# A change to a kernel

A Trainium2 kernel in Tile. Each change is traced through the code before it is run; then its result is given, and at the end why.

## The inputs

From the reference program:

~~~python
D_MODEL = 2048
BATCH = 1
SEQ = 512
DEPTH = 1
HEAD_DIM = 64
A_Q_HEADS = 12
A_KV_HEADS = 4
A_GROUP = A_Q_HEADS // A_KV_HEADS
WINDOW = 128
BLOCK = 128
B_HEADS = 12
C_HEADS = 4
C_HEAD_DIM = 128
MEM_TOKENS = 256
N_BRANCHES = 3
A_WIDTH = A_Q_HEADS * HEAD_DIM
A_KV_WIDTH = A_KV_HEADS * HEAD_DIM
B_WIDTH = B_HEADS * HEAD_DIM
C_WIDTH = C_HEADS * C_HEAD_DIM
EPS = 1e-6
NEG = -1e30
IN_SIZES = (A_WIDTH, A_KV_WIDTH, A_KV_WIDTH, A_WIDTH,
            B_WIDTH, B_WIDTH, B_WIDTH, B_WIDTH, B_HEADS,
            C_WIDTH, C_WIDTH,
            N_BRANCHES * D_MODEL)
IN_WIDTH = sum(IN_SIZES)
IN_OFFSETS = tuple(int(o) for o in np.cumsum(IN_SIZES)[:-1])
kernel_name = "hybrid_swa_fox_memory_gated_block"
_drawn_inputs = setup_inputs
def setup_inputs(seed: int = 0) -> dict:
    key = jax.random.key(seed)
    ks = jax.random.split(key, 20)
    f32 = jnp.float32
    nrm = lambda k, shape: jax.random.normal(k, shape, f32)
    return {
        "x": nrm(ks[0], (BATCH, SEQ, D_MODEL)),
        "mem": nrm(ks[1], (BATCH, MEM_TOKENS, D_MODEL)),
        "norm_gain": 1.0 + 0.02 * nrm(ks[2], (DEPTH, D_MODEL)),
        "mem_norm_gain": 1.0 + 0.02 * nrm(ks[3], (DEPTH, D_MODEL)),
        "w_in": nrm(ks[4], (DEPTH, D_MODEL, IN_WIDTH)) * D_MODEL ** -0.5,
        "b_forget": 3.0 + 0.5 * nrm(ks[5], (DEPTH, B_HEADS)),
        "q_gain_a": 1.0 + 0.02 * nrm(ks[6], (DEPTH, HEAD_DIM)),
        "k_gain_a": 1.0 + 0.02 * nrm(ks[7], (DEPTH, HEAD_DIM)),
        "sinks_a": 0.5 * nrm(ks[8], (DEPTH, A_Q_HEADS)),
        "q_gain_b": 1.0 + 0.02 * nrm(ks[9], (DEPTH, HEAD_DIM)),
        "k_gain_b": 1.0 + 0.02 * nrm(ks[10], (DEPTH, HEAD_DIM)),
        "q_gain_c": 1.0 + 0.02 * nrm(ks[11], (DEPTH, C_HEAD_DIM)),
        "k_gain_c": 1.0 + 0.02 * nrm(ks[12], (DEPTH, C_HEAD_DIM)),
        "w_mem_kv": nrm(ks[13], (DEPTH, D_MODEL, 2 * C_WIDTH)) * D_MODEL ** -0.5,
        "w_branch_a": nrm(ks[14], (DEPTH, A_WIDTH, D_MODEL)) * A_WIDTH ** -0.5,
        "w_branch_b": nrm(ks[15], (DEPTH, B_WIDTH, D_MODEL)) * B_WIDTH ** -0.5,
        "w_branch_c": nrm(ks[16], (DEPTH, C_WIDTH, D_MODEL)) * C_WIDTH ** -0.5,
        "w_out": nrm(ks[17], (DEPTH, D_MODEL, D_MODEL)) * D_MODEL ** -0.5,
    }
def setup_inputs(seed=0):
    import zlib
    import numpy as np
    out = dict(_drawn_inputs(seed))
    spreads = {}
    factors = {'norm_gain': 8.0,
     'mem_norm_gain': 8.0,
     'b_forget': 2.972,
     'q_gain_a': 8.0,
     'k_gain_a': 8.0,
     'sinks_a': 200.0,
     'q_gain_b': 8.0,
     'k_gain_b': 8.0,
     'q_gain_c': 8.0,
     'k_gain_c': 8.0}
    for name, (base, spread) in spreads.items():
        noise = np.random.default_rng([zlib.crc32(name.encode()), seed]).standard_normal(out[name].shape)
        drawn = base * np.exp(spread * noise) if base else spread * noise
        out[name] = __import__('jax').numpy.asarray(drawn.astype(out[name].dtype))
    for name, factor in factors.items():
        out[name] = (out[name] * factor).astype(out[name].dtype)
    return out
~~~

## The kernel

This version passes the check below.

~~~python
import heapq
import itertools
from contextlib import ExitStack
import numpy as np
import concourse.bass as bass
import concourse.tile as tile
from concourse import mybir
from concourse._compat import with_exitstack
from concourse.masks import make_identity
F32 = mybir.dt.float32
F32R = mybir.dt.float32r
AF = mybir.ActivationFunctionType
ALU = mybir.AluOpType
AX = mybir.AxisListType
PSUM = bass.MemoryType.PSUM
P = 128
D = 2048
S = 512
M = 256
KT = D // P
NT = S // P
EPS = 1e-6
NEG = -1e30
QA, KA, VA, ZA = 0, 768, 1024, 1280
QB, KB, VB, ZB, FB = 2048, 2816, 3584, 4352, 5120
QC, ZC, GATE = 5132, 5644, 6156
UK = 2
BOFF = (0, 512, 1024, 896)
BASES_B = (15, 24, 37, 47, 58, 71)
BASES_A = (12, 17.5, 23, 37.5, 43, 48.5, 54, 69, 74, 79, 84, 89)
BASES_C = (12, 22, 38, 48)
@with_exitstack
def tile_hybrid_block(ctx, tc, xT, x, memT, mem, ng, mng, w_in, b_forget, gqa, gka, sinks, gqb, gkb, gqc, gkc,
                      w_mem, w_a, w_b, w_c, w_out, relm, out):
    nc = tc.nc
    ve, ac, po, pe, sy = nc.vector, nc.scalar, nc.gpsimd, nc.tensor, nc.sync
    cp = ctx.enter_context(tc.tile_pool(name="cp", bufs=1))
    wp = ctx.enter_context(tc.tile_pool(name="wp", bufs=2))
    ps = ctx.enter_context(tc.tile_pool(name="ps", bufs=1, space=PSUM))
    def f32(ap):
        return ap.bitcast(F32)
    ident = cp.tile([P, P], F32, name="ident")
    make_identity(nc, ident)
    ngt = cp.tile([P, KT], F32, name="ngt")
    mngt = cp.tile([P, KT], F32, name="mngt")
    ac.dma_start(out=ngt, in_=ng)
    gains = {}
    mhalf = cp.tile([P, 32], F32, name="mhalf")
    po.memset(mhalf, -0.5)
    rstdb = cp.tile([P, S], F32, name="rstdb")
    warm = cp.tile([P, 32], F32, name="warm")
    ac.activation(warm, mhalf, AF.Exp)
    def late_constants():
        sy.dma_start(out=mngt, in_=mng)
        sy.dma_start(out=bfor, in_=b_forget.partition_broadcast(P))
        sy.dma_start(out=nsink, in_=sinks.partition_broadcast(P))
        later(20, lambda: po.tensor_scalar(nsink, nsink, -1.0, None, op0=ALU.mult))
        sy.dma_start(out=relt, in_=relm)
        for name, g, d in (("qa", gqa, 64), ("ka", gka, 64), ("qb", gqb, 64), ("kb", gkb, 64), ("qc", gqc, 128), ("kc", gkc, 128)):
            t = cp.tile([P, 1], F32, name=f"g_{name}")
            for o in range(0, P, d):
                sy.dma_start(out=t[o:o + d, :], in_=g)
            if name[0] == "q":
                t2 = cp.tile([P, 1], F32, name=f"gs_{name}")
                later(20, lambda t=t, t2=t2, d=d: ve.tensor_scalar(t2, t, float(np.float32(d) ** np.float32(-0.5)), None,
                                                                   op0=ALU.mult))
                t = t2
            gains[name] = t
    nsink = cp.tile([P, 12], F32, name="nsink")
    bfor = cp.tile([P, 12], F32, name="bfor")
    relt = cp.tile([P, 256], F32, name="relt")
    rstd = cp.tile([P, NT], F32, name="rstd")
    rstd2 = cp.tile([P, NT], F32, name="rstd2")
    mrstd = cp.tile([P, 2], F32, name="mrstd")
    cq = cp.tile([P, NT, 12], F32, name="cq")
    cdram = nc.dram_tensor("c_rows", (12, S), F32, kind="Internal").ap()
    ah = [cp.tile([P, UK, S], F32R, name=f"ah{i}", tag=f"ah{i}") for i in range(KT // UK)]
    al = [cp.tile([P, UK, S], F32R, name=f"al{i}", tag=f"al{i}") for i in range(KT // UK)]
    ys = {"B": cp.tile([P, 6, S], F32, name="ysB"), "A": cp.tile([P, 6, S], F32, name="ysA"),
          "C": cp.tile([P, 4, S], F32, name="ysC")}
    cnt = [0]
    agenda, seq = [], itertools.count()
    clock = [0.0]
    def at_slot(t, f):
        heapq.heappush(agenda, (t, next(seq), f))
    def later(dt, f):
        at_slot(clock[0] + dt, f)
    def tick():
        clock[0] += 0.5
        while agenda and agenda[0][0] <= clock[0]:
            heapq.heappop(agenda)[2]()
        for c in list(chains):
            c.advance()
    def flush():
        assert not chains
        while agenda:
            heapq.heappop(agenda)[2]()
    chains = []
    free = {"T": 2, "P": 2, "PT": 1, "Q": 3, "KH": 3, "KL": 2, "bias": 2, "cb": 2}
    def release(*names):
        for n in names:
            free[n] += 1
    class Chain:
        def __init__(self, base, steps):
            self.base = base
            self.steps = list(steps)
            chains.append(self)
        def advance(self):
            while self.steps and self.base + self.steps[0][0] <= clock[0]:
                o, takes, f = self.steps[0]
                if any(free[n] < takes.count(n) for n in takes):
                    self.base = clock[0] + 0.5 - o
                    return
                for n in takes:
                    free[n] -= 1
                self.steps.pop(0)
                f()
            if not self.steps:
                chains.remove(self)
    def weights(r0, segs, rows):
        cnt[0] += 1
        if not rows and cnt[0] % 2:
            raw = at.p.tile([P, 2, 512], F32, tag="cb", bufs=2, name=f"raw{cnt[0]}")
        else:
            raw = wp.tile([P, 2, 512], F32, tag="raw", name=f"raw{cnt[0]}")
        n = 0
        for w, c0, cn in segs:
            if rows:
                src = w[r0:r0 + 2 * P, c0:c0 + cn].rearrange("(k p) n -> p k n", p=P)
            else:
                src = w[r0:r0 + P, c0:c0 + 2 * cn].rearrange("p (k n) -> p k n", n=cn)
            sy.dma_start(out=raw[:, :, n:n + cn], in_=src)
            n += cn
        res = []
        for i in range(2):
            hi = wp.tile([P, 512], F32R, tag="whi", bufs=4, name=f"whi{cnt[0]}_{i}")
            lo = wp.tile([P, 512], F32R, tag="wlo", bufs=4, name=f"wlo{cnt[0]}_{i}")
            ac.copy(hi[:, :n], raw[:, i, :n])
            def low(i=i, hi=hi, lo=lo):
                ve.tensor_sub(lo[:, :n], raw[:, i, :n], f32(hi[:, :n]))
            if cnt[0] < 2:
                low()
            else:
                later(0.5 + 0.5 * i, low)
            res.append((hi, lo, n))
        return res
    def psum_pj(name):
        return ps.tile([P, 512], F32, tag="pj", bufs=4, name=name)
    class Stream:
        def __init__(self):
            self.units = []
            self.next_load = 0
            self.loaded = {}
        def add(self, name, segs, kind, act, nkt, evac, pre=None):
            banks = {}
            nu = nkt if kind == "mem" else nkt // UK
            for u in range(nu):
                self.units.append((name, segs, kind, act, evac, pre, u, nu, banks))
        def load(self, i):
            while self.next_load <= min(i, len(self.units) - 1):
                j = self.next_load
                name, segs, kind, act, evac, pre, u, nu, banks = self.units[j]
                if pre is not None and kind != "mem":
                    pre(u)
                if j == 0:
                    self.loaded[j] = first_unit(segs)
                elif kind == "mem":
                    self.loaded[j] = weights(u * P, segs, False)
                    pre(u)
                else:
                    self.loaded[j] = weights(u * UK * P, segs, True)
                self.next_load += 1
        def run(self, i):
            self.load(i + 1)
            name, segs, kind, act, evac, pre, u, nu, banks = self.units[i]
            ws = self.loaded.pop(i)
            xh, xl = act(u)
            last = u == nu - 1
            if kind == "mem":
                work = [(2 * c + t, c, 0, t) for c in range(2) for t in range(2)]
            elif last:
                work = [(b, k, k, b) for b in range(4) for k in range(UK)]
            else:
                work = [(b, k, k, b) for k in range(UK) for b in range(4)]
            todo = {}
            for b, w, k, t in work:
                todo[b] = todo.get(b, 0) + 3
                if u == 0 and b not in banks:
                    banks[b] = psum_pj(f"{name}_{b}")
            fresh = set(banks) if u == 0 else set()
            seqs = []
            for b, w, k, t in work:
                hi, lo, n = ws[w]
                c = slice(t * P, (t + 1) * P)
                if kind == "chan":
                    pb = banks[b]
                    ops = [(hi[:, c], xh[:, k, :]), (hi[:, c], xl[:, k, :]), (lo[:, c], xh[:, k, :])]
                else:
                    pb = banks[b][:, :n]
                    ops = [(xh[:, k, c], hi[:, :n]), (xh[:, k, c], lo[:, :n]), (xl[:, k, c], hi[:, :n])]
                seqs.append([(b, pb, a, m) for a, m in ops])
            if i == 0:
                seqs = [[q[o] for q in seqs[4 * k:4 * k + 4]] for k in range(UK) for o in range(3)]
            done = 0
            for ops in seqs:
                for b, pb, a, m in ops:
                    todo[b] -= 1
                    pe.matmul(pb, a, m, start=b in fresh, stop=last and not todo[b])
                    fresh.discard(b)
                    done += 1
                    if last and not todo[b]:
                        evac(b, banks[b])
                    if done % 3 == 0:
                        tick()
    st = Stream()
    def act_x(u):
        return ah[u], al[u]
    tok = tc.tile_pool(name="tok", bufs=1)
    tokp = tok.__enter__()
    early = tc.tile_pool(name="early", bufs=1)
    earlyp = early.__enter__()
    acc = earlyp.tile([P, UK, S], F32, name="acc")
    def x_part(u, t, k):
        g = ngt[:, u * UK + k:u * UK + k + 1]
        ac.activation(ah[u][:, k, :], t[:, k, :], AF.Copy, scale=g)
        return lambda: ve.scalar_tensor_tensor(out=al[u][:, k, :], in0=t[:, k, :], scalar=g, in1=f32(ah[u][:, k, :]),
                                               op0=ALU.mult, op1=ALU.subtract)
    def first_unit(segs):
        (w, c0, n), = segs
        raw = wp.tile([P, 2, 512], F32, tag="raw", name="raw0")
        t = earlyp.tile([P, UK, S], F32, tag="xraw", bufs=2, name="xraw0")
        res = []
        for k in range(UK):
            sy.dma_start(out=t[:, k, :], in_=xT[k * P:(k + 1) * P, :])
            sy.dma_start(out=raw[:, k, :n], in_=w[k * P:(k + 1) * P, c0:c0 + n])
        for k in range(UK):
            hi = wp.tile([P, 512], F32R, tag="whi", bufs=4, name=f"whi0_{k}")
            lo = wp.tile([P, 512], F32R, tag="wlo", bufs=4, name=f"wlo0_{k}")
            low = x_part(0, t, k)
            ve.tensor_copy(hi[:, :n], raw[:, k, :n])
            ve.tensor_sub(lo[:, :n], raw[:, k, :n], f32(hi[:, :n]))
            low()
            res.append((hi, lo, n))
        later(1, lambda: ac.activation(acc, t, AF.Square))
        return res
    def load_x(u):
        if u == 0:
            return
        t = earlyp.tile([P, UK, S], F32, tag="xraw", bufs=2, name=f"xraw{u}")
        sy.dma_start(out=t, in_=xT[u * UK * P:(u + 1) * UK * P, :].rearrange("(k p) n -> p k n", p=P))
        for k in range(UK):
            x_part(u, t, k)()
        sq = earlyp.tile([P, UK, S], F32, tag="xsq", bufs=2, name=f"xsq{u}")
        def square():
            ac.activation(sq, t, AF.Square)
            po.tensor_tensor(acc, acc, sq, op=ALU.add)
        later(1.5, square)
    def x_norm():
        ones = earlyp.tile([P, 2], F32, name="ones")
        po.memset(ones, 1.0)
        b = sbank("x_ss")
        ve.tensor_tensor(acc[:, 0, :], acc[:, 0, :], acc[:, 1, :], op=ALU.add)
        for t in range(NT):
            pe.matmul(b[:, 2 * t:2 * t + 2], acc[:, 0, t * P:(t + 1) * P], ones, start=(t == 0), stop=(t == NT - 1))
        v = earlyp.tile([P, NT], F32, name="v_x")
        ve.tensor_scalar(v, b[:, :2 * NT].rearrange("p (t c) -> p t c", c=2)[:, :, 0], 1.0 / D, EPS, op0=ALU.mult, op1=ALU.add)
        power(rstd, v, NT)
        later(2, lambda: ve.scalar_tensor_tensor(out=rstd2, in0=rstd, scalar=1.0 / 64, in1=rstd, op0=ALU.mult, op1=ALU.mult))
    def x_rows():
        bb = earlyp.tile([P, NT, P], F32, name="rstd_cols")
        ve.tensor_copy(bb, rstd.unsqueeze(2).to_broadcast([P, NT, P]))
        rb = sbank("rstd_rows")
        for t in range(NT):
            pe.matmul(rb[:, t * P:(t + 1) * P], bb[:, t, :], ident, start=(t == 0), stop=(t == NT - 1))
        ve.tensor_copy(rstdb, rb)
    def power(out_ap, v, n):
        po.tensor_tensor(out_ap, v, mhalf[:, :n], op=ALU.pow)
    def mem_norm(t0):
        ss = earlyp.tile([P, 2, 2], F32, name="ss_m")
        def load(t, c):
            r = earlyp.tile([P, 1024], F32, tag="xtok", bufs=2, name=f"xt{t}{c}")
            sy.dma_start(out=r, in_=mem[t * P:(t + 1) * P, c * 1024:(c + 1) * 1024])
            later(10, lambda: ac.activation(r, r, AF.Square, accum_out=ss[:, t, c:c + 1]))
        def finish():
            v = earlyp.tile([P, 2], F32, name="v_m")
            ve.tensor_tensor(v, ss[:, :, 0], ss[:, :, 1], op=ALU.add)
            ve.tensor_scalar(v, v, 1.0 / D, EPS, op0=ALU.mult, op1=ALU.add)
            power(mrstd, v, 2)
        for k in range(4):
            at_slot(t0 + 6 * k, lambda k=k: load(k // 2, k % 2))
        at_slot(t0 + 32, finish)
    def qk_tile(name, tag, n, bufs):
        return tokp.tile([P, NT, n], F32, tag=tag, bufs=bufs, name=name)
    def normalise(t, nh, hd, name, wait, bare=None):
        n = nh * hd
        r = tokp.tile([P, 3, 8], F32, tag="nr", bufs=4, name=f"nr_{name}")
        ss, v, rs = (r[:, i, :nh] for i in range(3))
        tv = t.rearrange("p (h d) -> p h d", d=hd)
        def square():
            j = tokp.tile([P, 512], F32, tag="sc", bufs=2, name=f"sq_{name}")
            ac.activation(j[:, :n], t, AF.Square)
            later(1, lambda: mean(j))
        def mean(j):
            ve.tensor_reduce(ss, j[:, :n].rearrange("p (h d) -> p h d", d=hd), axis=AX.X, op=ALU.add)
            ve.tensor_scalar(v, ss, 1.0 / hd if bare is None else rstd2[:, bare:bare + 1], EPS, op0=ALU.mult, op1=ALU.add)
            power(rs, v, nh)
        def scale():
            if bare is not None:
                ve.tensor_scalar(rs, rs, rstd[:, bare:bare + 1], None, op0=ALU.mult)
            ve.tensor_tensor(tv, tv, rs.unsqueeze(2).to_broadcast([P, nh, hd]), op=ALU.mult)
        later(wait, square)
        later(wait + 3, scale)
    toks = {}
    def evac_qk(key, tag, n, hd, bufs, scale=rstd, nt=NT, after=None, wait=0.5):
        nh = n // hd
        state = {}
        def f(b, pb, c0=0):
            if after is not None:
                after(b, pb)
            if b == 0:
                state["t"] = tokp.tile([P, nt, n], F32, tag=tag, bufs=bufs, name=f"t_{key}")
            t = state["t"]
            if scale is None:
                ac.copy(t[:, b, :], pb[:, c0:c0 + n])
            else:
                ac.activation(t[:, b, :], pb[:, c0:c0 + n], AF.Copy, scale=scale[:, b:b + 1])
            normalise(t[:, b, :], nh, hd, f"{key}{b}", wait, b if scale is None else None)
            if b == nt - 1:
                toks[key] = t
        return f
    def evac_v(key, nh):
        state = {}
        def f(b, pb, c0=0):
            if b == 0:
                state["v"] = tokp.tile([P, NT, nh, P], F32R, tag="V", bufs=1, name=f"V_{key}")
            v = state["v"]
            n = nh * 64
            src = pb[:, c0:c0 + n].rearrange("p (h d) -> p h d", d=64)
            ac.activation(v[:, b, :, 0:64], src, AF.Copy, scale=rstd[:, b:b + 1])
            ve.scalar_tensor_tensor(out=v[:, b, :, 64:128], in0=src, scalar=rstd[:, b:b + 1],
                                    in1=f32(v[:, b, :, 0:64]), op0=ALU.mult, op1=ALU.subtract)
            if b == NT - 1:
                toks[key] = v
        return f
    fl = cp.tile([P, NT, 12], F32, name="fl")
    def evac_f(b, pb):
        ve.scalar_tensor_tensor(out=fl[:, b, :], in0=pb[:, 384:396], scalar=rstd[:, b:b + 1], in1=bfor,
                                op0=ALU.mult, op1=ALU.add)
        if b == NT - 1:
            later(5, forget)
    def forget():
        def T(n):
            return earlyp.tile([P, NT * 12], F32, name=f"f_{n}")
        xv = fl.rearrange("p t h -> p (t h)")
        a, e, d, r, s, z, q, lf = (T(n) for n in "aedrszql")
        ops = [lambda: ve.scalar_tensor_tensor(out=a, in0=xv, scalar=-1.0, in1=xv, op0=ALU.mult, op1=ALU.max),
               lambda: ac.activation(e, a, AF.Exp, scale=-1.0),
               lambda: None,
               lambda: ve.tensor_scalar(d, e, 2.0, None, op0=ALU.add),
               lambda: ve.reciprocal(r, d),
               lambda: ve.tensor_mul(s, e, r),
               lambda: ve.tensor_mul(z, s, s),
               lambda: ve.tensor_scalar(q, z, 1.0 / 15, None, op0=ALU.mult)]
        for c in (13, 11, 9, 7, 5, 3):
            ops.append(lambda c=c: ve.scalar_tensor_tensor(out=q, in0=q, scalar=1.0 / c, in1=z, op0=ALU.add, op1=ALU.mult))
        ops += [lambda: ve.scalar_tensor_tensor(out=q, in0=q, scalar=1.0, in1=s, op0=ALU.add, op1=ALU.mult),
                lambda: ve.tensor_scalar(d, xv, 0.0, None, op0=ALU.min),
                lambda: ve.scalar_tensor_tensor(out=lf, in0=q, scalar=-2.0, in1=d, op0=ALU.mult, op1=ALU.add)]
        for n, f in enumerate(ops):
            later(0.5 * n, f)
        lfv = lf.rearrange("p (t h) -> p t h", h=12)
        later(11, lambda: forget_rows(lfv))
    def forget_rows(lfv):
        free["T"] -= 1
        later(1, lambda: release("T"))
        tp = tbank("f_tp")
        for t in range(NT):
            pe.transpose(tp[:12, t * P:(t + 1) * P], lfv[:, t, :], ident)
        rows = earlyp.tile([12, S], F32, name="f_rows")
        ve.tensor_copy(rows, tp[:12, :])
        zero = earlyp.tile([12, S], F32, name="f_zero")
        po.memset(zero, 0.0)
        cr = earlyp.tile([12, S], F32, name="f_cum")
        ve.tensor_tensor_scan(cr, rows, zero, 0.0, op0=ALU.add, op1=ALU.add)
        sy.dma_start(out=cdram, in_=cr)
        later(5, lambda: forget_cols(cr))
    def forget_cols(cr):
        free["T"] -= 1
        later(1, lambda: release("T"))
        tq = tbank("f_tq")
        for t in range(NT):
            pe.transpose(tq[:, t * 12:(t + 1) * 12], cr[:, t * P:(t + 1) * P], ident[:12, :12])
        ve.tensor_copy(cq.rearrange("p t h -> p (t h)"), tq[:, :48])
    class Attn:
        pass
    at = Attn()
    def tbank(name):
        return ps.tile([P, 512], F32, tag="T", bufs=2, name=name)
    def sbank(name):
        return ps.tile([P, 512], F32, tag="S", bufs=2, name=name)
    def avbank(name):
        return ps.tile([P, 512], F32, tag="T", bufs=2, name=name)
    def heads_T(t, col, nt, name):
        tb = tbank(name)
        for k in range(nt):
            pe.transpose(tb[:, k * P:(k + 1) * P], t[:, k, col:col + P], ident)
        return tb
    def q_stack(tb, half, g, name, n=S):
        q = at.p.tile([P, S], F32R, tag="Q", bufs=3, name=name)
        r = slice(half * 64, half * 64 + 64)
        ac.activation(q[0:64, :], tb[r, :], AF.Copy, scale=g[r, :])
        later(1, lambda: ve.scalar_tensor_tensor(out=q[64:128, :], in0=tb[r, :], scalar=g[r, :], in1=f32(q[0:64, :]),
                                                 op0=ALU.mult, op1=ALU.subtract))
        return q
    def k_stack(tb, half, g, name):
        kh = at.p.tile([P, S], F32R, tag="KH", bufs=3, name=name)
        kl = at.p.tile([64, S], F32R, tag="KL", bufs=2, name=name + "l")
        r = slice(half * 64, half * 64 + 64)
        ac.activation(kh[0:64, :], tb[r, :], AF.Copy, scale=g[r, :])
        later(1, lambda: ve.scalar_tensor_tensor(out=kl, in0=tb[r, :], scalar=g[r, :], in1=f32(kh[0:64, :]),
                                                 op0=ALU.mult, op1=ALU.subtract))
        ac.activation(kh[64:128, :], tb[r, :], AF.Copy, scale=g[r, :])
        return kh, kl
    def split(dst_hi, dst_lo, src):
        ac.copy(dst_hi, src)
        def low():
            ve.tensor_tensor(dst_lo, src, f32(dst_hi), op=ALU.subtract)
            release("T")
        later(0.5, low)
    def pv_out(av, dst, half, name):
        def copy():
            tmp = tokp.tile([P, 512], F32, tag="sc", bufs=2, name=name)
            ac.copy(tmp[0:64, :], av[64:128, :])
            later(1, lambda: add(tmp))
        def add(tmp):
            ve.tensor_tensor(dst, av[0:64, :], tmp[0:64, :], op=ALU.add)
            release("T")
        later(0.5, copy)
    def scores(dst, q, kh, kl, i, ks):
        qs = slice(i * P, (i + 1) * P)
        pe.matmul(dst, q[:, qs], kh[:, ks], start=True, stop=False)
        pe.matmul(dst, q[0:64, qs], kl[:, ks], start=False, stop=True)
    def scaled(p, den, i):
        ve.reciprocal(den[:, 4 + i:5 + i], den[:, i:i + 1])
        po.tensor_scalar(p, p, den[:, 4 + i:5 + i], None, op0=ALU.mult)
    def head_B(h, kv):
        s = {}
        def s1(i):
            q, kh, kl, v, hv, cb = kv()
            if i == 0:
                s["p"] = at.p.tile([P, 1288], F32, tag="P", bufs=2, name=f"pB{h}")
                s["den"] = at.p.tile([P, 8], F32, tag="den", bufs=2, name=f"denB{h}")
            p, den = s["p"], s["den"]
            o = (0, 128, 384, 768)[i]
            n = (i + 1) * P
            bi = s["b", i]
            sb = sbank(f"sB{h}_{i}")
            scores(sb[:, :n], q, kh, kl, i, slice(0, n))
            pi = p[:, o:o + n]
            nm = at.p.tile([P, 1], F32, tag="nm", bufs=4, name=f"nmB{h}_{i}")
            ve.tensor_tensor_reduce(out=pi, in0=sb[:, :n], in1=bi[:, :n], scale=-1.0, scalar=3.0e38,
                                    op0=ALU.add, op1=ALU.min, accum_out=nm)
            release("bias")
            later(0.5, lambda: ac.activation(pi, pi, AF.Exp, bias=nm, scale=-1.0, accum_out=den[:, i:i + 1]))
            later(2, lambda: scaled(pi, den, i))
        def sb(i):
            n = (i + 1) * P
            bi = at.p.tile([P, S], F32, tag="bias", bufs=2, name=f"biB{h}_{i}")
            po.tensor_scalar(bi[:, :n], kv()[5][:, :n], -1.0, cq[:, i, h:h + 1], op0=ALU.mult, op1=ALU.add)
            po.affine_select(out=bi[:, i * P:n], in_=bi[:, i * P:n], pattern=[[-1, P]], compare_op=ALU.is_ge,
                             fill=NEG, base=0, channel_multiplier=1)
            s["b", i] = bi
        def s2(g):
            p = s["p"]
            if g == 0:
                s["hi"] = at.p.tile([P, 1280], F32R, tag="PH", bufs=1, name=f"phB{h}")
                s["lo"] = at.p.tile([P, 1280], F32R, tag="PL", bufs=1, name=f"plB{h}")
            off = (0, 128, 384, 768)
            grp, o, n = (((0,), 0, 512), ((1, 3), 512, 512), ((2,), 1024, 256))[g]
            tb = tbank(f"ptB{h}_{grp[0]}")
            c = 0
            for j in grp:
                for i in range(j, NT):
                    pe.transpose(tb[:, c:c + P], p[:, off[i] + j * P:off[i] + (j + 1) * P], ident)
                    c += P
            split(s["hi"][:, o:o + n], s["lo"][:, o:o + n], tb[:, :n])
        def s3():
            q, kh, kl, v, hv, cb = kv()
            av = avbank(f"avB{h}")
            for j in range(NT):
                n = S - j * P
                for w, t in enumerate((s["hi"], s["lo"])):
                    pe.matmul(av[:, j * P:], v[:, j, hv, :], t[:, BOFF[j]:BOFF[j] + n],
                              start=(j == 0 and w == 0), stop=(j == NT - 1 and w == 1))
            pv_out(av, ys["B"][(h % 2) * 64:(h % 2) * 64 + 64, h // 2, :], h % 2, f"avsB{h}")
        def done():
            release("Q", "KH", "KL", *(["cb"] if h % 2 else []))
        steps = [(-4, ["bias"], lambda: sb(0)), (-2, ["bias"], lambda: sb(1)), (0, ["P"], lambda: s1(0)),
                 (1, [], lambda: s1(1)), (1.5, ["bias"], lambda: sb(2)), (2.5, ["bias"], lambda: sb(3)),
                 (3, [], lambda: s1(2)), (4, [], lambda: (s1(3), done())),
                 (11, ["T", "PT"], lambda: s2(0)), (12.5, ["T"], lambda: s2(1)),
                 (14, ["T"], lambda: (s2(2), release("P"))), (17, ["T"], lambda: (s3(), release("PT")))]
        return steps
    slopes = np.exp2((np.float32(-8.0) * np.arange(1, 13, dtype=np.float32) / np.float32(12)).astype(np.float32)).astype(np.float32)
    def head_A(h, kv):
        s = {}
        def s1(pr):
            q, kh, kl, v, hv = kv()
            if pr == 0:
                bi = s["bi"] = at.p.tile([P, S], F32, tag="bias", bufs=2, name=f"biA{h}")
                po.tensor_scalar(bi[:, :256], relt, -float(slopes[h]), None, op0=ALU.mult)
                p = at.p.tile([P, 1288], F32, tag="P", bufs=2, name=f"pA{h}")
                s["den"] = at.p.tile([P, 8], F32, tag="den", bufs=2, name=f"denA{h}")
                s["p"] = p[:, :1028].rearrange("p (i k) -> p i k", k=257)
                ve.tensor_copy(s["p"][:, :, 256:257], nsink[:, h:h + 1].unsqueeze(1).to_broadcast([P, NT, 1]))
            bi, den, pv = s["bi"], s["den"], s["p"]
            sb = sbank(f"sA{h}_{pr}").rearrange("p (i k) -> p i k", k=256)
            for i in (2 * pr, 2 * pr + 1):
                c = P if i == 0 else 0
                scores(sb[:, i % 2, c:], q, kh, kl, i, slice(i * P - P + c, i * P + P))
            for i in (2 * pr, 2 * pr + 1):
                c = P if i == 0 else 0
                nm = at.p.tile([P, 1], F32, tag="nm", bufs=4, name=f"nmA{h}_{i}")
                ve.tensor_tensor_reduce(out=pv[:, i, c:256], in0=sb[:, i % 2, c:], in1=bi[:, c:256], scale=-1.0,
                                        scalar=nsink[:, h:h + 1], op0=ALU.add, op1=ALU.min, accum_out=nm)
                later(0.5, lambda i=i, c=c, nm=nm: ac.activation(
                    pv[:, i, c:257], pv[:, i, c:257], AF.Exp, bias=nm, scale=-1.0, accum_out=den[:, i:i + 1]))
                later(2, lambda i=i, c=c: scaled(pv[:, i, c:256], den, i))
        def s2(g):
            pv = s["p"]
            if g == 0:
                s["hi"] = at.p.tile([P, 1280], F32R, tag="PH", bufs=1, name=f"phA{h}")
                s["lo"] = at.p.tile([P, 1280], F32R, tag="PL", bufs=1, name=f"plA{h}")
            tb = tbank(f"ptA{h}_{g}")
            c = 0
            for j in (2 * g, 2 * g + 1):
                pe.transpose(tb[:, c:c + P], pv[:, j, 128:256], ident)
                c += P
                if j < NT - 1:
                    pe.transpose(tb[:, c:c + P], pv[:, j + 1, 0:128], ident)
                    c += P
            o = g * 512
            split(s["hi"][:, o:o + c], s["lo"][:, o:o + c], tb[:, :c])
        def s3():
            q, kh, kl, v, hv = kv()
            av = avbank(f"avA{h}")
            for j in (0, 2, 1, 3):
                n = 256 if j < 3 else 128
                for w, t in enumerate((s["hi"], s["lo"])):
                    pe.matmul(av[:, j * P:j * P + n], v[:, j, hv, :], t[:, j * 256:j * 256 + n],
                              start=(j == 0 and w == 0), stop=(j == 3 and w == 1))
            pv_out(av, ys["A"][(h % 2) * 64:(h % 2) * 64 + 64, h // 2, :], h % 2, f"avsA{h}")
        def done():
            release("Q", "bias", *(["KH", "KL"] if h % 3 == 2 else []))
        return [(0, ["P", "bias"], lambda: s1(0)), (1, [], lambda: (s1(1), done())), (6.5, ["T", "PT"], lambda: s2(0)),
                (8, ["T"], lambda: (s2(1), release("P"))), (11, ["T"], lambda: (s3(), release("PT")))]
    def head_C(h, kv):
        s = {}
        def s1(pr):
            qh, ql, kh, kl, vh, vl = kv()
            if pr == 0:
                p = at.p.tile([P, 1288], F32, tag="P", bufs=2, name=f"pC{h}")
                s["den"] = at.p.tile([P, 8], F32, tag="den", bufs=2, name=f"denC{h}")
                s["p"] = p[:, :1024].rearrange("p (i k) -> p i k", k=M)
            pv, den = s["p"], s["den"]
            sb = sbank(f"sC{h}_{pr}").rearrange("p (i k) -> p i k", k=M)
            for i in (2 * pr, 2 * pr + 1):
                qs = slice(i * P, (i + 1) * P)
                dst = sb[:, i % 2, :]
                pe.matmul(dst, qh[:, qs], kh, start=True, stop=False)
                pe.matmul(dst, qh[:, qs], kl, start=False, stop=False)
                pe.matmul(dst, ql[:, qs], kh, start=False, stop=True)
            nm = at.p.tile([P, 2], F32, tag="nm2", bufs=2, name=f"nmC{h}_{pr}")
            ve.tensor_reduce(nm, sb, axis=AX.X, op=ALU.max, negate=True)
            for i in (2 * pr, 2 * pr + 1):
                later(0.5, lambda i=i: ac.activation(pv[:, i, :], sb[:, i % 2, :], AF.Exp, bias=nm[:, i % 2:i % 2 + 1],
                                                     scale=1.0, accum_out=den[:, i:i + 1]))
                later(2, lambda i=i: scaled(pv[:, i, :], den, i))
        def s2(j):
            pv = s["p"]
            if j == 0:
                s["hi"] = at.p.tile([P, 1280], F32R, tag="PH", bufs=1, name=f"phC{h}")
                s["lo"] = at.p.tile([P, 1280], F32R, tag="PL", bufs=1, name=f"plC{h}")
            tb = tbank(f"ptC{h}_{j}")
            for i in range(NT):
                pe.transpose(tb[:, i * P:(i + 1) * P], pv[:, i, j * P:(j + 1) * P], ident)
            split(s["hi"][:, j * S:(j + 1) * S], s["lo"][:, j * S:(j + 1) * S], tb)
        def s3():
            qh, ql, kh, kl, vh, vl = kv()
            av = avbank(f"avC{h}")
            c = slice(h * P, (h + 1) * P)
            n = 0
            for j in range(2):
                ph, pl = s["hi"][:, j * S:(j + 1) * S], s["lo"][:, j * S:(j + 1) * S]
                for a, m in ((vh[:, j, c], ph), (vh[:, j, c], pl), (vl[:, j, c], ph)):
                    pe.matmul(av, a, m, start=(n == 0), stop=(n == 5))
                    n += 1
            y = ys["C"][:, h, :]
            if ("C", h - h % 2) in ahead:
                later(1, lambda: ve.tensor_tensor(y, av, y, op=ALU.mult))
            else:
                later(1, lambda: ac.copy(y, av))
            later(1, lambda: release("T"))
        def done():
            release("Q", "Q", "KH", "KH")
        return [(0, ["P"], lambda: s1(0)), (1, [], lambda: (s1(1), done())), (6.5, ["T", "PT"], lambda: s2(0)),
                (8, ["T"], lambda: (s2(1), release("P"))), (11, ["T"], lambda: (s3(), release("PT")))]
    def plan(bases, heads):
        t0 = clock[0]
        for base, steps in zip(bases, heads, strict=True):
            Chain(t0 + base, steps)
    def heads_B(part):
        cache = {}
        def prep(pr, which):
            if which == "q":
                cb = at.p.tile([P, 2, S], F32, tag="cb", bufs=2, name=f"cb{part}{pr}")
                for e in range(2):
                    h = part * 6 + 2 * pr + e
                    sy.dma_start(out=cb[:, e, :], in_=cdram[h:h + 1, :].partition_broadcast(P))
                cache[pr, "c"] = cb
            src = toks[f"{which}B{part}"]
            tb = heads_T(src, pr * P, NT, f"t{which}B{part}{pr}")
            f, g = (q_stack, "qb") if which == "q" else (k_stack, "kb")
            cache[pr, which] = [f(tb, e, gains[g], f"{which}B{part}{pr}{e}") for e in range(2)]
            later(1, lambda: release("T"))
        def mk(hl):
            def kv():
                q, k = cache[hl // 2, "q"][hl % 2], cache[hl // 2, "k"][hl % 2]
                return q, k[0], k[1], toks[f"vB{part}"], hl, cache[hl // 2, "c"][:, hl % 2, :]
            pre = [(-11, ["T", "Q", "Q", "cb"], lambda: prep(hl // 2, "q")),
                   (-8, ["T", "KH", "KH", "KL", "KL"], lambda: prep(hl // 2, "k"))] if hl % 2 == 0 else []
            return pre + head_B(part * 6 + hl, kv)
        return [mk(hl) for hl in range(6)]
    def heads_A():
        qc_, kc_ = {}, {}
        def prep_q(h):
            part, pr = h // 6, (h % 6) // 2
            tq = heads_T(toks[f"qA{part}"], pr * P, NT, f"tqA{h}")
            qc_[h // 2] = [q_stack(tq, e, gains["qa"], f"qA{h}{e}") for e in range(2)]
            later(1, lambda: release("T"))
        def prep_k(g):
            tk = heads_T(toks["kA"], (g // 2) * P, NT, f"tkA{g}")
            kc_[g] = k_stack(tk, g % 2, gains["ka"], f"kA{g}")
            later(1, lambda: release("T"))
        def mk(h):
            def kv():
                g = h // 3
                return qc_[h // 2][h % 2], kc_[g][0], kc_[g][1], toks["vA"], g
            pre = [(-7, ["T", "Q", "Q"], lambda: prep_q(h))] if h % 2 == 0 else []
            pre += [(-5, ["T", "KH", "KL"], lambda: prep_k(h // 3))] if h % 3 == 0 else []
            return pre + head_A(h, kv)
        return [mk(h) for h in range(12)]
    def heads_C():
        cache = {}
        def prep_q(h):
            tq = heads_T(toks[f"qC{h // 2}"], (h % 2) * P, NT, f"tqC{h}")
            qh = at.p.tile([P, S], F32R, tag="Q", bufs=3, name=f"qhC{h}")
            ql = at.p.tile([P, S], F32R, tag="Q", bufs=3, name=f"qlC{h}")
            ac.activation(qh, tq, AF.Copy, scale=gains["qc"])
            later(1, lambda: ve.scalar_tensor_tensor(out=ql, in0=tq, scalar=gains["qc"], in1=f32(qh),
                                                     op0=ALU.mult, op1=ALU.subtract))
            cache["q", h] = (qh, ql)
            later(1, lambda: release("T"))
        def prep_k(h):
            tk = heads_T(toks["mk"], h * P, 2, f"tkC{h}")
            kh = at.p.tile([P, S], F32R, tag="KH", bufs=3, name=f"khC{h}")
            kl = at.p.tile([P, S], F32R, tag="KH", bufs=3, name=f"klC{h}")
            ac.activation(kh[:, :M], tk[:, :M], AF.Copy, scale=gains["kc"])
            later(1, lambda: ve.scalar_tensor_tensor(out=kl[:, :M], in0=tk[:, :M], scalar=gains["kc"],
                                                     in1=f32(kh[:, :M]), op0=ALU.mult, op1=ALU.subtract))
            cache["k", h] = (kh[:, :M], kl[:, :M])
            later(1, lambda: release("T"))
        def mk(h):
            def kv():
                return cache["q", h] + cache["k", h] + toks["mv"]
            return [(-7, ["T", "Q", "Q"], lambda: prep_q(h)), (-5, ["T", "KH", "KH"], lambda: prep_k(h))] + head_C(h, kv)
        return [mk(h) for h in range(4)]
    def two(f, g, split_at):
        def e(b, pb):
            f(b, pb, 0)
            g(b, pb, split_at)
        return e
    def b_chunks(part):
        c = part * 384
        st.add(f"qB{part}", [(w_in, QB + c, 384)], "tok", act_x, KT,
               evac_qk(f"qB{part}", "tq", 384, 64, 2, **({} if part else {"scale": None, "wait": 8})),
               None if part else load_x)
        segs = [(w_in, KB + c, 384)] + ([] if part else [(w_in, FB, 12)])
        st.add(f"kB{part}", segs, "tok", act_x, KT, evac_qk(f"kB{part}", "tk", 384, 64, 1, after=None if part else evac_f))
        st.add(f"vB{part}", [(w_in, VB + c, 384)], "tok", act_x, KT, evac_v(f"vB{part}", 6))
    b_chunks(0)
    n_p1 = len(st.units)
    b_chunks(1)
    n_p2 = len(st.units)
    for part in range(2):
        st.add(f"qA{part}", [(w_in, QA + part * 384, 384)], "tok", act_x, KT, evac_qk(f"qA{part}", "tq", 384, 64, 2))
    st.add("kvA", [(w_in, KA, 512)], "tok", act_x, KT, two(evac_qk("kA", "tk", 256, 64, 1), evac_v("vA", 4), 256))
    n_p3 = len(st.units)
    mact = {}
    def load_m(k0):
        if k0 == 0:
            mem_acts(0)
        if k0 % 2 == 1 and k0 + 1 < KT:
            mem_acts((k0 + 1) // 2)
    def mem_acts(u):
        t = tokp.tile([P, 512], F32, tag="sc", bufs=2, name=f"mraw{u}")
        tv = t.rearrange("p (k n) -> p k n", k=UK)
        sy.dma_start(out=tv, in_=memT[u * UK * P:(u + 1) * UK * P, :].rearrange("(k p) n -> p k n", p=P))
        h = at.p.tile([P, S], F32R, tag="KH", bufs=3, name=f"mh{u}").rearrange("p (k n) -> p k n", k=UK)
        l = at.p.tile([P, S], F32R, tag="Q", bufs=3, name=f"ml{u}").rearrange("p (k n) -> p k n", k=UK)
        mact[u] = (h, l)
        def part(k):
            g = mngt[:, u * UK + k:u * UK + k + 1]
            ac.activation(h[:, k, :], tv[:, k, :], AF.Copy, scale=g)
            later(0.5, lambda: ve.scalar_tensor_tensor(out=l[:, k, :], in0=tv[:, k, :], scalar=g, in1=f32(h[:, k, :]),
                                                       op0=ALU.mult, op1=ALU.subtract))
        for k in range(UK):
            if u == 0:
                part(k)
            else:
                later(1 + 0.5 * k, lambda k=k: part(k))
    ev_mk = evac_qk("mk", "tk", 512, 128, 1, scale=mrstd, nt=2, wait=3)
    mvs = {}
    def evac_m(b, pb):
        if b < 2:
            ev_mk(b, pb)
            return
        t = b - 2
        if t == 0:
            mvs["v"] = tokp.tile([P, 2, 2, 512], F32R, tag="V", bufs=1, name="V_C")
        v = mvs["v"]
        ac.activation(v[:, 0, t, :], pb, AF.Copy, scale=mrstd[:, t:t + 1])
        ve.scalar_tensor_tensor(out=v[:, 1, t, :], in0=pb, scalar=mrstd[:, t:t + 1], in1=f32(v[:, 0, t, :]),
                                op0=ALU.mult, op1=ALU.subtract)
        if t == 1:
            toks["mv"] = (v[:, 0], v[:, 1])
    ev_c = [evac_qk(f"qC{i}", "tq", 256, 128, 2) for i in range(2)]
    zorder = (("B", 0), ("B", 2), ("B", 4), ("C", 0), ("A", 0), ("A", 2), ("A", 4), ("C", 2))
    zcol = {"A": ZA, "B": ZB, "C": ZC}
    ahead = {("C", 0)}
    def evac_z(c):
        state, fin, mul = {}, [], []
        def f(b, pb):
            br, i = zorder[2 * c + b // 2]
            e = b % 2
            y = ys[br][:, i:i + 2, :]
            if e == 0:
                state[b] = at.p.tile([P, 2, S], F32, tag="cb", bufs=2, name=f"z{br}{i}")
            z = state[b - e]
            pre = (br, i) in ahead
            ve.tensor_tensor(y[:, e, :] if pre else z[:, e, :], pb, rstdb, op=ALU.mult)
            if e == 0:
                return
            if not pre:
                later(0.5, lambda: ve.tensor_tensor(y, y, z, op=ALU.mult))
            fin.append(lambda: ac.activation(z, y if pre else z, AF.Sigmoid))
            mul.append(lambda: ve.tensor_tensor(y, y, z, op=ALU.mult))
            if b == 3:
                later(1, lambda: [g() for g in fin])
                later(4, mul[0])
                later(5, mul[1])
        return f
    def add_z(c):
        segs = [(w_in, zcol[br] + i * P, 2 * P) for br, i in zorder[2 * c:2 * c + 2]]
        st.add(f"z{c}", segs, "chan", act_x, KT, evac_z(c))
    add_z(0)
    add_z(1)
    st.add("qC", [(w_in, QC, 512)], "tok", act_x, KT, two(ev_c[0], ev_c[1], 256))
    n_p4 = len(st.units)
    st.add("mem", [(w_mem, 0, 512)], "mem", lambda u: tuple(a[:, u % UK:u % UK + 1, :] for a in mact[u // UK]), KT,
           evac_m, load_m)
    n_pm = len(st.units)
    for c in range(2, 4):
        add_z(c)
    n_p5 = len(st.units)
    yacc = [None] * 4
    lp = {}
    ysplit = {}
    def evac_g(br, cg):
        state = {}
        def f(b, pb):
            if b == 0:
                state["g"] = lp["p"].tile([P, 4, S], F32, tag="g", bufs=1, name=f"g{br}{cg}")
                lp["g"] = state["g"]
            g = state["g"]
            ve.tensor_tensor(g[:, b, :], pb, rstdb, op=ALU.mult)
            if b % 2 == 1:
                later(0.5, lambda: ac.activation(g[:, b - 1:b + 1, :], g[:, b - 1:b + 1, :], AF.Sigmoid))
            if b == 3 and br == "C" and cg == 3:
                for i, dt in enumerate((1.5, 3, 9, 11, 13, 15)):
                    later(dt, lambda i=i: split_y(i))
        return f
    def evac_u(br, cg, first, last):
        def f(b, pb):
            if b == 0 and first:
                yacc[cg] = lp["p"].tile([P, 4, S], F32, name=f"yacc{cg}")
            g = lp["g"][:, b, :]
            y = yacc[cg][:, b, :]
            if first:
                ve.tensor_tensor(y, pb, g, op=ALU.mult)
                return
            tmp = lp["p"].tile([P, S], F32, tag="tmp", bufs=2, name=f"um{br}{cg}{b}")
            ve.tensor_tensor(tmp, pb, g, op=ALU.mult)
            po.tensor_tensor(y, y, tmp, op=ALU.add)
            if last and cg == 3 and b % 2 == 1:
                later(10 + b, lambda: split_y(6 + b // 2))
        return f
    def split_y(i):
        yh = cp.tile([P, UK, S], F32R, tag=f"ah{i}", name=f"yh{i}")
        yl = cp.tile([P, UK, S], F32R, tag=f"al{i}", name=f"yl{i}")
        src = yacc[i // 2][:, 2 * (i % 2):2 * (i % 2) + 2, :]
        ac.copy(yh, src)
        later(1, lambda: ve.tensor_tensor(yl, src, f32(yh), op=ALU.subtract))
        ysplit[i] = (yh, yl)
    def split_ys(br, u):
        h = lp["p"].tile([P, UK, S], F32R, tag=f"ysh{u}", bufs=1, name=f"ysh{br}{u}")
        l = lp["p"].tile([P, UK, S], F32R, tag=f"ysl{u}", bufs=1, name=f"ysl{br}{u}")
        src = ys[br][:, u * UK:(u + 1) * UK, :]
        ac.copy(h, src)
        later(1, lambda: ve.tensor_tensor(l, src, f32(h), op=ALU.subtract))
        ysplit[(br, u)] = (h, l)
    def act_ys(br):
        return lambda u: ysplit[(br, u)]
    def plan_ys(br, nk):
        def pre(u):
            if u in (2, 4, 6) and u // 2 - 1 < nk // UK:
                later(1, lambda: split_ys(br, u // 2 - 1))
        return pre
    br_w = {"A": (w_a, 6, 0), "B": (w_b, 6, 1), "C": (w_c, 4, 2)}
    order = ("B", "A", "C")
    for n, br in enumerate(order):
        w, nk, gi = br_w[br]
        for cg in range(4):
            st.add(f"g{br}{cg}", [(w_in, GATE + gi * D + cg * 512, 512)], "chan", act_x, KT, evac_g(br, cg),
               plan_ys(br, nk) if cg == 0 else None)
            st.add(f"u{br}{cg}", [(w, cg * 512, 512)], "chan", act_ys(br), nk, evac_u(br, cg, n == 0, n == 2))
    n_p6 = len(st.units)
    def evac_o(cg):
        def f(b, pb):
            r = xr[cg, b]
            ve.tensor_tensor(r, pb, r, op=ALU.add)
            sy.dma_start(out=out[b * P:(b + 1) * P, cg * 512:(cg + 1) * 512], in_=r)
        return f
    xr = {}
    def load_r(cg):
        def f(u):
            if u != 0:
                return
            for b in range(4):
                xr[cg, b] = lp["p"].tile([P, 512], F32, tag="xr", bufs=4, name=f"xr{cg}{b}")
                po.dma_start(out=xr[cg, b], in_=x[b * P:(b + 1) * P, cg * 512:(cg + 1) * 512])
        return f
    for cg in range(4):
        st.add(f"o{cg}", [(w_out, cg * 512, 512)], "tok", lambda u: ysplit[u], KT, evac_o(cg), load_r(cg))
    def run(lo, hi):
        for k in range(lo, hi):
            st.run(k)
    manual = tc.manual_schedule(engines={mybir.EngineType.PE, mybir.EngineType.DVE, mybir.EngineType.Activation, mybir.EngineType.Pool})
    manual.__enter__()
    wz = earlyp.tile([P, S], F32R, name="wz")
    ve.memset(rstdb, 0.0)
    ve.tensor_copy(wz, rstdb)
    wb = tbank("warm_up")
    for _ in range(9):
        pe.matmul(wb, wz[:, :P], wz, start=True, stop=True)
    st.load(1)
    at_slot(20, late_constants)
    at_slot(34, x_norm)
    run(0, 8)
    mem_norm(clock[0] + 4)
    later(12, x_rows)
    run(8, n_p1)
    early.__exit__(None, None, None)
    atp = tc.tile_pool(name="at", bufs=1)
    at.p = atp.__enter__()
    plan(BASES_B, heads_B(0))
    run(n_p1, n_p2)
    plan(BASES_B, heads_B(1))
    run(n_p2, n_p3)
    plan(BASES_A, heads_A())
    run(n_p3, n_pm)
    plan(BASES_C, heads_C())
    run(n_pm, n_p5)
    flush()
    atp.__exit__(None, None, None)
    tok.__exit__(None, None, None)
    with tc.tile_pool(name="late", bufs=1) as latep:
        lp["p"] = latep
        run(n_p5, len(st.units))
        flush()
        manual.__exit__(None, None, None)
_NAMES = ["xT", "x", "memT", "mem", "ng", "mng", "w_in", "b_forget", "gqa", "gka", "sinks", "gqb", "gkb", "gqc", "gkc",
          "w_mem", "w_a", "w_b", "w_c", "w_out", "relm"]
def kernel(**inputs):
    import concourse.bacc as bacc
    from concourse.bass_utils import run_bass_kernel_spmd
    def layer(n):
        return np.asarray(inputs[n])[0]
    xi, mi = layer("x"), layer("mem")
    rel = np.arange(P)[:, None] + P - np.arange(2 * P)[None, :]
    relm = np.where((rel >= 0) & (rel < P), rel, 1e33).astype(np.float32)
    vals = {
        "xT": xi.T, "x": xi, "memT": mi.T, "mem": mi,
        "ng": layer("norm_gain").reshape(KT, P).T, "mng": layer("mem_norm_gain").reshape(KT, P).T,
        "w_in": layer("w_in"), "b_forget": layer("b_forget").reshape(1, 12), "sinks": layer("sinks_a").reshape(1, 12),
        "gqa": layer("q_gain_a").reshape(64, 1), "gka": layer("k_gain_a").reshape(64, 1),
        "gqb": layer("q_gain_b").reshape(64, 1), "gkb": layer("k_gain_b").reshape(64, 1),
        "gqc": layer("q_gain_c").reshape(128, 1), "gkc": layer("k_gain_c").reshape(128, 1),
        "w_mem": layer("w_mem_kv"), "w_a": layer("w_branch_a"), "w_b": layer("w_branch_b"), "w_c": layer("w_branch_c"),
        "w_out": layer("w_out"), "relm": relm,
    }
    nc = bacc.Bacc("TRN2", target_bir_lowering=False, num_devices=1)
    arrays, args = {}, {}
    for n in _NAMES:
        a = np.ascontiguousarray(vals[n])
        arrays[f"in_{n}_dram"] = a
        args[n] = nc.dram_tensor(f"in_{n}_dram", a.shape, mybir.dt.from_np(a.dtype), kind="ExternalInput").ap()
    out = nc.dram_tensor("out_0_dram", (S, D), F32, kind="ExternalOutput").ap()
    with tile.TileContext(nc) as tc:
        tile_hybrid_block(tc, *[args[n] for n in _NAMES], out)
    r = run_bass_kernel_spmd(nc, [arrays], core_ids=[0])
    return r.results[0]["out_0_dram"].reshape(1, S, D)
~~~

## The check

Each version is built for the chip and then run in the instruction-level simulator with its race detector on. The run must end, and the outputs must be finite and agree with the reference within bounds. A version can fail by a data race, a semaphore race, a deadlock, NaN or inf, wrong values, a read of memory that it has not written, or a refusal by the build. The simulator fills memory that was never written with NaN and refuses most reads of bytes that still belong to an earlier tile. Tile gives a tile its slot at its first write; tiles of one tag take their slots in the order in which the code first writes them, while other ready work may be reordered; a deadlock over slots is found when the kernel is built.

## Change 1, to the kernel above

~~~diff
--- before.py
+++ after.py
@@ -26,7 +26,7 @@
 QC, ZC, GATE = 5132, 5644, 6156
 UK = 2
 BOFF = (0, 512, 1024, 896)
-BASES_B = (15, 24, 37, 47, 58, 71)
+BASES_B = ((15, 24, 37, 47, 58, 71), (15, 24, 37, 47, 58, 71))
 BASES_A = (12, 17.5, 23, 37.5, 43, 48.5, 54, 69, 74, 79, 84, 89)
 BASES_C = (12, 22, 38, 48)
 @with_exitstack
@@ -228,7 +228,7 @@
     def first_unit(segs):
         (w, c0, n), = segs
         raw = wp.tile([P, 2, 512], F32, tag="raw", name="raw0")
-        t = earlyp.tile([P, UK, S], F32, tag="xraw", bufs=2, name="xraw0")
+        t = earlyp.tile([P, UK, S], F32, tag="xraw", bufs=3, name="xraw0")
         res = []
         for k in range(UK):
             sy.dma_start(out=t[:, k, :], in_=xT[k * P:(k + 1) * P, :])
@@ -246,7 +246,7 @@
     def load_x(u):
         if u == 0:
             return
-        t = earlyp.tile([P, UK, S], F32, tag="xraw", bufs=2, name=f"xraw{u}")
+        t = earlyp.tile([P, UK, S], F32, tag="xraw", bufs=3, name=f"xraw{u}")
         sy.dma_start(out=t, in_=xT[u * UK * P:(u + 1) * UK * P, :].rearrange("(k p) n -> p k n", p=P))
         for k in range(UK):
             x_part(u, t, k)()
@@ -683,7 +683,7 @@
     def b_chunks(part):
         c = part * 384
         st.add(f"qB{part}", [(w_in, QB + c, 384)], "tok", act_x, KT,
-               evac_qk(f"qB{part}", "tq", 384, 64, 2, **({} if part else {"scale": None, "wait": 8})),
+               evac_qk(f"qB{part}", "tq", 384, 64, 2, **({} if part else {"scale": None, "wait": 12})),
                None if part else load_x)
         segs = [(w_in, KB + c, 384)] + ([] if part else [(w_in, FB, 12)])
         st.add(f"kB{part}", segs, "tok", act_x, KT, evac_qk(f"kB{part}", "tk", 384, 64, 1, after=None if part else evac_f))
@@ -838,8 +838,11 @@
     def evac_o(cg):
         def f(b, pb):
             r = xr[cg, b]
-            ve.tensor_tensor(r, pb, r, op=ALU.add)
-            sy.dma_start(out=out[b * P:(b + 1) * P, cg * 512:(cg + 1) * 512], in_=r)
+            w = 256 if cg == 3 and b == 3 else 512
+            for o in range(0, 512, w):
+                c = slice(o, o + w)
+                ve.tensor_tensor(r[:, c], pb[:, c], r[:, c], op=ALU.add)
+                (ac if o else sy).dma_start(out=out[b * P:(b + 1) * P, cg * 512 + o:cg * 512 + o + w], in_=r[:, c])
         return f
     xr = {}
     def load_r(cg):
@@ -861,21 +864,21 @@
     ve.memset(rstdb, 0.0)
     ve.tensor_copy(wz, rstdb)
     wb = tbank("warm_up")
-    for _ in range(9):
+    for _ in range(5):
         pe.matmul(wb, wz[:, :P], wz, start=True, stop=True)
     st.load(1)
     at_slot(20, late_constants)
-    at_slot(34, x_norm)
+    at_slot(36.5, x_norm)
     run(0, 8)
     mem_norm(clock[0] + 4)
-    later(12, x_rows)
+    later(20, x_rows)
     run(8, n_p1)
     early.__exit__(None, None, None)
     atp = tc.tile_pool(name="at", bufs=1)
     at.p = atp.__enter__()
-    plan(BASES_B, heads_B(0))
+    plan(BASES_B[0], heads_B(0))
     run(n_p1, n_p2)
-    plan(BASES_B, heads_B(1))
+    plan(BASES_B[1], heads_B(1))
     run(n_p2, n_p3)
     plan(BASES_A, heads_A())
     run(n_p3, n_pm)
~~~

### Trace

1. The diff, hunk by hunk.
- `BASES_B` becomes a pair of two 6-tuples; the two `plan` calls index it.
- Tag `xraw` in `earlyp` goes from bufs 2 to 3, in both `first_unit` and `load_x`.
- The qB0 evacuation delay `wait` goes from 8 to 12. It touches tags `sc` and `nr`, and tiles `rstd`, `rstd2` and `tq`.
- `evac_o` stores the block cg=3, b=3 as two 256-column halves, the second from the ACT queue. It touches tags `pj` and `xr`, and `out`.
- The warm-up matmuls go from 9 to 5, in a PSUM tile of tag T.
- `x_norm` moves from slot 34 to 36.5, and `x_rows` from +12 to +20. They touch the S banks, `acc`, `rstd`, `rstd2` and `rstdb`.

2. `BASES_B`. `plan` does `zip(bases, heads, strict=True)`. `BASES_B[0]` and `BASES_B[1]` each have 6 numbers, and `heads_B` returns 6 step lists. The values equal the old tuple, and no other line reads `BASES_B`. The chains therefore get the same bases, and nothing moves there.

3. Clock scale, needed for the moved slots. A tok unit has 8 work items of 3 matmuls, so 24 matmuls and 8 ticks of 0.5, which is 4 clocks. qB0 is units 0 to 7 and spans clocks 0 to 32; kB0 spans 32 to 64, vB0 64 to 96. `run(0, 8)` ends at 32, so `mem_norm` still gets t0 = 36 and `x_rows` lands at 52 instead of 44.

4. Space for the third `xraw` slot. One tile is 2×512×4 = 4096 B per partition. Does the early phase still fit?
- `cp` is about 103168 B: `ah` and `al` 65536, `ys` 32768, `rstdb` 2048, `relt` 1024, the rest small.
- `wp` is 8192 + 8192 + 8192 = 24576.
- `tokp` is tq 12288, tk 6144, V 12288, nr 384, sc 4096, which is 35200. These three total 162944.
- `earlyp` is now acc 4096, xraw 12288, xsq 8192, xtok 8192, rstd_cols 2048, the eight f_ tiles 1536, f_rows, f_zero and f_cum 6144, wz 2048, and four small tiles 128: 44672. The sum is 207616.
- The `at` pool opens only after `early.__exit__` and takes Q 6144, KH 6144, KL 4096, P 10304, bias 4096, PH and PL 10240, cb 8192, small 256: 49472, so 212416.

The Trainium skill's SBUF page gives about 208 KiB usable, 212992 B. The enlarged `earlyp` is smaller than the `at` pool that takes its place over the same base pools, so the peak is unchanged. The growth fits.

5. Slots of `xraw`. xraw0 and xraw1 are written in `st.load(1)`, xraw2 in `run(1)`, and xraw3 in `run(2)`, now reusing slot 0. The readers of xraw0 are the `x_part` ops and `ac.activation(acc, t, AF.Square)` at clock 1. xraw3 is requested at clock 8, after all of them in program order. The last, xraw7, is loaded in `run(6)` at clock 24 and takes slot 7 mod 3 = 1, whose previous tile xraw4 is loaded at 12 and squared at 13.5. Every reuse waits on readers issued earlier, so no wait cycle forms. Both `tile` calls say bufs=3, so the tag is consistent.

6. Is `acc` complete at `x_norm`? The last `square` is put down at 24 + 1.5 = 25.5, and `po.tensor_tensor(acc, acc, sq, ...)` follows there. `x_norm` at 36.5 reads `acc` afterwards in program order, with the Pool-to-DVE dependence tracked by Tile. Closed.

7. Do the readers of `rstd` and `rstd2` come after their new writes? `power(rstd, v, NT)` is issued at 36.5, and `later(2, ...)` issues `rstd2` at 38.5. In the last qB0 unit, work is bank-major with 6 matmuls a bank, so `evac` runs at 28.5, 29.5, 30.5 and 31.5. qB0 uses `scale` None, so `ac.copy(t[:, b, :], pb[:, c0:c0 + n])` reads no `rstd`.

`normalise` with wait 12 puts `square` at 40.5 for b=0, `mean` at 41.5 and `scale` at 43.5. For b=3 they are 43.5, 44.5 and 46.5. `mean` reads `rstd2[:, bare:bare + 1]` at 41.5 at the earliest, three clocks after 38.5. Had the wait stayed at 8, `mean` would have been issued at 37.5, before the write of `rstd2`; the two edits move together. The next `rstd` reader is kB0's evacuation at 60.5. `x_rows` at 52 reads it too. No read precedes its write.

8. Tags `sc` and `nr` after the delay. The `sc` squares are first written at 40.5, 41.5, 42.5 and 43.5 and each is read one clock later by `ve.tensor_reduce`. With two slots, the third at 42.5 needs the first one's reader, issued at 41.5. At an equal time such as 41.5, the mean of b=0 and the square of b=1 touch different slots, so their order does not matter. kB0's squares start at 61. `nr` has 4 slots; the qB0 tiles finish at 46.5, and kB0's first `nr` write is at 62. No cycle on the manual engine orders arises.

9. `tq` consumer. Could a head read qB0 before `scale`? `toks["qB0"]` is set at 31.5, but the first `prep` runs at 96 + 15 − 11 = 100. The last scale is issued at 46.5. Order holds with a wide margin.

10. `x_rows` at 52. It writes `bb` from `earlyp`, which closes at 96, so the tile is live. Its S bank comes after x_ss, whose DVE read is issued at 36.5; two S slots exist and no head uses them before 96. `ve.tensor_copy(rstdb, rb)` overwrites the zeros that `ve.tensor_copy(wz, rstdb)` read at the start; that order is kept by Tile. The first reader of `rstdb` is `evac_z`, after `n_p3`, far later.

`rb` columns are filled by four matmuls with start only at t=0. By the Trainium skill's PSUM page, the first clears the bank's bits on the quadrants written and the later ones, on disjoint columns, find them clear and overwrite. The matmul shape is unchanged; only the slot moved.

11. PE and Pool neighbours of `x_norm` at 36.5. On DVE come the `acc` add, then the `v` op waiting on PE. On PE the x_ss matmuls wait only on that add and the `ones` memset. Pool then computes the power. Each wait points to an instruction issued earlier, so no circle exists. `mem_norm` loads from 36 use `xtok` and sync DMA only.

12. Warm-up. `wb` is written by 5 matmuls with `start=True, stop=True` and nothing reads it. Its T slot frees after the last matmul. The removed matmuls carry no hand-written wait, and the HAM clock affects time only. Closed.

13. `evac_o`. For the other 15 blocks w = 512, so `range(0, 512, 512)` gives o = 0 with the old add and the sync store. For cg=3, b=3, o = 0 and 256: `r[:, 0:256]` goes to columns 1536 to 1791 by `sy`, and `r[:, 256:512]` to 1792 to 2047 by `ac`. Both halves together are exactly the old block.

Operand legality: DVE takes one PSUM input, `pb`, one SBUF input, fp32, at byte offset 1024 in the bank, aligned. The store is a plain fp32 SBUF to DRAM copy, which the Trainium skill allows from SP or ACT. ACT issued one at the start, `ac.dma_start(out=ngt, in_=ng)`.

Could the two stores race with each other or with the second add? The first store reads the left half and the second add writes the right half; the DRAM ranges are disjoint, so no order between the queues is needed. Each store depends on its own add through Tile. The `evac` is called only when `todo[b]` reaches 0 on the last unit, so PE has no later write in that bank. Nothing after it on ACT waits for something behind the store.

14. Weighing. Nothing found fails on any schedule. The riskiest new access is the read of `rstd2` in `mean` against the later `x_norm`; the new `"wait": 12` closes it, 41.5 after 38.5. Space is covered by the larger `at` pool. The forecast is a pass.

Verdict before the run: it passes the check (chance of passing: 95 in 100).

### Result

The version passed the check.

## Why change 1 passed

A near version read memory that it had not written, or went out of bounds:

~~~text
RuntimeError: Attempt to read data for sbuf tensor rstd2_81 (id: 16) accessed memory that's uninitialized
~~~

From that version to this one:

~~~diff
--- before.py
+++ after.py
@@ -684,5 +684,5 @@
         c = part * 384
         st.add(f"qB{part}", [(w_in, QB + c, 384)], "tok", act_x, KT,
-               evac_qk(f"qB{part}", "tq", 384, 64, 2, **({} if part else {"scale": None, "wait": 8})),
+               evac_qk(f"qB{part}", "tq", 384, 64, 2, **({} if part else {"scale": None, "wait": 12})),
                None if part else load_x)
         segs = [(w_in, KB + c, 384)] + ([] if part else [(w_in, FB, 12)])
@@ -865,5 +865,5 @@
     ve.tensor_copy(wz, rstdb)
     wb = tbank("warm_up")
-    for _ in range(9):
+    for _ in range(5):
         pe.matmul(wb, wz[:, :P], wz, start=True, stop=True)
     st.load(1)
~~~

The delicate place is the order of issue between `x_norm` and the first q normalisation. Moving `x_norm` from slot 34 to 36.5 moves `later(2, lambda: ve.scalar_tensor_tensor(out=rstd2, ...))` from 36 to 38.5. `mean`, which reads `rstd2[:, bare:bare + 1]`, is issued at the evacuation slot plus `wait` plus 1. Bank 0 of qB0 is evacuated at 28.5, so a wait of 8 puts that read at 37.5 and a wait of 12 puts it at 41.5. The line that holds is `{"scale": None, "wait": 12}`.

The near version has `"wait": 8`. Its message names `rstd2_81` as uninitialized: at 37.5 nothing had written the tile. Likely the reader is the bank 0 `mean`, since the message does not name the instruction. The five warm-up matmuls do not shift the clock, which only `tick` advances, so they cannot cause or cure this.

The earlier passing kernel kept the order with 36 before 37.5. The deciding rule comes from the code and the message: a read set down before its only writer finds unwritten memory, and Tile by itself draws a dependency only on a write already traced.

The trace in hindsight. Step 7 decided it: `rstd2` is written at 38.5 and first read at 41.5, and it predicted the near version's fault with the read at 37.5. One false sentence there: "The next `rstd` reader is kB0's evacuation at 60.5". `scale` reads `rstd[:, bare:bare + 1]` from 43.5 to 46.5, and `x_rows` reads it at 52, as the same step then adds; all follow the write at 36.5, so the finding stands. The byte sums, 207616 and 212416, and the `xraw` slots recount correctly. The result settles, for the build and the simulator, the fit of the third `xraw` slot, the slot order of `sc` and the split last store. A chip run is not run.

To carry over. When a producer scheduled by slot is moved later, recompute the issue slot of each reader from its evacuation slot and its delay, earliest bank first, and check that the reader's delay moved enough in the same change.
